# A change to a kernel

A Trainium2 kernel in Tile for eight cores. Each change is traced through the code before it is run; then its result is given, and at the end why.

## The inputs

From the reference program:

~~~python
D_MODEL = 1024
BATCH = 1
SEQ = 1024
DEPTH = 1
HEAD_DIM = 64
MIX_WIDTH = D_MODEL
A_HEADS = (MIX_WIDTH // 2) // HEAD_DIM
A_KV_HEADS = 2
A_GROUP = A_HEADS // A_KV_HEADS
B_HEADS = (MIX_WIDTH // 2) // HEAD_DIM
WINDOW = 128
BLOCK = 128
D_FF = 4 * D_MODEL
EPS = 1e-6
A_Q_W = A_HEADS * HEAD_DIM
A_KV_W = A_KV_HEADS * HEAD_DIM
B_W = B_HEADS * HEAD_DIM
IN_SPLITS = tuple(np.cumsum([A_Q_W, A_KV_W, A_KV_W, B_W, B_W, B_W]).tolist())
IN_WIDTH = A_Q_W + 2 * A_KV_W + 3 * B_W + B_HEADS
kernel_name = "hybrid_swa_sinks_fox_sqrelu"
_drawn_inputs = setup_float32
def setup_float32(seed: int = 0) -> dict:
    key = jax.random.key(0)
    ks = jax.random.split(key, 14)
    f32 = jnp.float32
    x = jax.random.normal(ks[0], (BATCH, SEQ, D_MODEL), f32)
    attn_norm_g = 1.0 + 0.02 * jax.random.normal(ks[1], (D_MODEL,), f32)
    w_in = jax.random.normal(ks[2], (D_MODEL, IN_WIDTH), f32) * D_MODEL ** -0.5
    b_forget = 2.0 + 0.5 * jax.random.normal(ks[3], (B_HEADS,), f32)
    q_norm_a = 1.0 + 0.02 * jax.random.normal(ks[4], (HEAD_DIM,), f32)
    k_norm_a = 1.0 + 0.02 * jax.random.normal(ks[5], (HEAD_DIM,), f32)
    sink_logits = 0.5 * jax.random.normal(ks[6], (A_HEADS,), f32)
    q_norm_b = 1.0 + 0.02 * jax.random.normal(ks[7], (HEAD_DIM,), f32)
    k_norm_b = 1.0 + 0.02 * jax.random.normal(ks[8], (HEAD_DIM,), f32)
    w_out = jax.random.normal(ks[9], (MIX_WIDTH, D_MODEL), f32) * MIX_WIDTH ** -0.5
    mlp_norm_g = 1.0 + 0.02 * jax.random.normal(ks[10], (D_MODEL,), f32)
    w_up = jax.random.normal(ks[11], (D_MODEL, D_FF), f32) * D_MODEL ** -0.5
    w_down = jax.random.normal(ks[12], (D_FF, D_MODEL), f32) * D_FF ** -0.5
    return {"x": x, "attn_norm_g": attn_norm_g, "w_in": w_in, "b_forget": b_forget,
            "q_norm_a": q_norm_a, "k_norm_a": k_norm_a, "sink_logits": sink_logits,
            "q_norm_b": q_norm_b, "k_norm_b": k_norm_b, "w_out": w_out,
            "mlp_norm_g": mlp_norm_g, "w_up": w_up, "w_down": w_down}
def setup_float32(seed=0):
    import zlib
    import numpy as np
    out = dict(_drawn_inputs(seed))
    spreads = {}
    factors = {'attn_norm_g': 4.898,
     'q_norm_a': 8.0,
     'k_norm_a': 8.0,
     'q_norm_b': 8.0,
     'k_norm_b': 8.0,
     'mlp_norm_g': 8.97,
     'sink_logits': 8.0}
    for name, (base, spread) in spreads.items():
        noise = np.random.default_rng([zlib.crc32(name.encode()), seed]).standard_normal(out[name].shape)
        drawn = base * np.exp(spread * noise) if base else spread * noise
        out[name] = __import__('jax').numpy.asarray(drawn.astype(out[name].dtype))
    for name, factor in factors.items():
        out[name] = (out[name] * factor).astype(out[name].dtype)
    return out
def setup_inputs():
    return {k: jnp.asarray(v).astype(jnp.bfloat16) for k, v in setup_float32(0).items()}
~~~

## The kernel

This version passes the check below. Lines that stand in the diff are not repeated here, as marked.

~~~python
import ml_dtypes
import numpy as np
import concourse.bass as bass
import concourse.tile as tile
from concourse import mybir
from concourse.kernels.custom_comms.operand import DstId, get_peer_info, remote_transfer
from concourse.libnrt import PhysicalAddress, logical_to_physical_core_id
F32 = mybir.dt.float32
BF = mybir.dt.bfloat16
FP = mybir.dt.float16
ALU = mybir.AluOpType
ACT = mybir.ActivationFunctionType
AX = mybir.AxisListType
P = 128
NB = 8
GROUPS = [list(range(8))]
NEG = -1.0e30
EPS = 1e-6
MANUAL = {mybir.EngineType.PE, mybir.EngineType.Activation, mybir.EngineType.DVE}
def input_shard_spec():
    return {}
def core_on_chip(arm, r):
    lg = arm.logical - arm.logical % 8 + r
    return PhysicalAddress.from_phys(logical_to_physical_core_id(lg, arm.node_id_4), node_id=arm.node_id_4)
def split_mask(mask):
    bits = [1 << b for b in range(16) if mask >> b & 1]
    n = len(bits) // 8
    return [sum(bits[g * n : (g + 1) * n]) for g in range(8)]
def tables():
    q = np.arange(P)[:, None]
    k = np.arange(P)[None, :]
    ident = np.eye(P, dtype=np.float32)
    causal = np.where(k <= q, 0.0, NEG).astype(np.float32)
    tri = (q <= k).astype(np.float32)
    ones = np.ones((P, P), np.float32)
    cst = np.concatenate([ident, causal, causal.T, tri, ones], 1)
    ab = np.zeros((8, P, 4 * P), np.float32)
    for h in range(8):
        s = 2.0 ** -(h + 1)
        diag = np.where(k <= q, -s * (q - k), NEG)
        prev = np.where(k > q, -s * (q + P - k), NEG)
        ab[h] = np.concatenate([prev, diag, prev.T, diag.T], 1)
    return cst.astype(ml_dtypes.bfloat16), ab.astype(ml_dtypes.bfloat16)
def kernel(tc, ins, outs):
# ... lines 45 to 50 stand in the diff
    x = ins["x"][0]
    w_in = ins["w_in"].rearrange("(c p) e -> p c e", p=P)
    w_out = ins["w_out"]
    w_up = ins["w_up"].rearrange("(c p) e -> p c e", p=P)
    w_down = ins["w_down"].rearrange("(c p) e -> p c e", p=P)
    out = outs[0][0]
    nc.scalar.preload_act_table_set("natural_log_exp_and_others")
    from contextlib import ExitStack
    with ExitStack() as st:
        cp = st.enter_context(tc.sbuf_pool(name="const", bufs=1))
        wp = st.enter_context(tc.sbuf_pool(name="wts", bufs=1))
        sp = st.enter_context(tc.sbuf_pool(name="work", bufs=2))
        ps = st.enter_context(tc.psum_pool(name="ps", bufs=1))
        xlo = wp.tile([P, 4, 1024], BF, name="xlo", tag="xlo")
        xhi = wp.tile([P, 4, 1024], BF, name="xhi", tag="wd1_2")
        xb = [(xlo if i < 4 else xhi)[:, i % 4, :] for i in range(NB)]
        cst = cp.tile([P, 5 * P], BF, name="cst")
# ... lines 68 to 77 stand in the diff
            for g in range(3):
# ... lines 79 to 97 stand in the diff
        sb = cp.tile([P, 2], BF, name="sb")
        for o, n in enumerate(("sink_logits", "b_forget")):
# ... lines 100 to 105 stand in the diff
        xown = cp.tile([P, 1024], BF, name="xown")
        nc.sync.dma_start(
            out=xown[:],
            in_=x.rearrange("(i r a) d -> r i a d", i=8, r=8)[bass.ds(pid_s, 1)].rearrange("o i a d -> (o i) a d"),
        )
        wo = wp.tile([P, 8, 1024], BF, name="wo")
        for j in range(4):
            for z in range(2):
                nc.sync.dma_start(
                    out=wo[64 * z : 64 * z + 64, 2 * j : 2 * j + 2, :],
                    in_=w_out[z * 512 + j * 128 : z * 512 + (j + 1) * 128, :].rearrange("(r p) e -> p r e", p=64),
                )
        wu = [wp.tile([P, 8, 512], BF, name=f"wu{j}", tag=f"wu{j}") for j in range(8)]
        for j in range(8):
            for c in range(0, 8, 2):
                nc.sync.dma_start(
                    out=wu[j][:, c : c + 2, :], in_=w_up[:, c : c + 2, j * 512 : (j + 1) * 512]
                )
        wd = [[wp.tile([P, 8, 512], BF, name=f"wd{h}_{j}", tag=f"wd{h}_{j}") for j in range(4)] for h in range(2)]
        for h in range(2):
            for j in range(4):
                for c in range(0, 8, 2):
                    nc.sync.dma_start(
                        out=wd[h][j][:, c : c + 2, :],
                        in_=w_down[:, j * 8 + c : j * 8 + c + 2, h * 512 : (h + 1) * 512],
                    )
        man = tc.manual_schedule(engines=MANUAL)
        st.enter_context(man)
        epsb = cp.tile([P, 1], F32, name="epsb")
# ... lines 135 to 145 stand in the diff
        idf = cp.tile([P, P], FP, name="idf")
        nc.vector.tensor_copy(idf[:], idb)
        g1f = cp.tile([P, 8], F32, name="g1f")
        nc.vector.tensor_copy(g1f[:], g1[:])
        win = cp.tile([P, 8, 385], FP, name="win", tag="win")
        def scale_win(cs):
            for c in cs:
                if c % 2 == 0:
                    nc.vector.tensor_scalar(
                        out=win[:, c, :], in0=wraw[:, c, 0:385], scalar1=g1f[:, c : c + 1], scalar2=None, op0=ALU.mult
                    )
                else:
                    nc.scalar.activation(
                        out=win[:, c, :], in_=wraw[:, c, 0:385], func=ACT.Copy, scale=g1f[:, c : c + 1]
                    )
        cmask = cst[:, P : 3 * P]
        tro = cp.tile([P, 2 * P], FP, name="tro")
        nc.gpsimd.tensor_copy(tro[:], cst[:, 3 * P : 5 * P])
        tri = tro[:, 0:P]
        ones = tro[:, P : 2 * P]
        sbf = cp.tile([P, 2], F32, name="sbf")
        nc.gpsimd.tensor_copy(sbf[:], sb[:])
        g2f = cp.tile([P, 8], F32, name="g2f")
        nc.gpsimd.tensor_copy(g2f[:], g2[:])
        tsrc = [cp.tile([P, 4, P], FP, name=f"tsrc{i}") for i in range(3)]
        maug = [cp.tile([P, 2, P], FP, name=f"maug{i}") for i in range(2)]
        es = [cp.tile([P, 2], F32, name=f"es{i}") for i in range(2)]
# ... lines 173 to 178 stand in the diff
        spsum = cp.tile([P, 1], F32, name="spsum")
        nc.gpsimd.memset(spsum[:], 0.0)
        recv = [cp.tile([64, 8, P], BF, name=f"recv{h}") for h in range(2)]
        S = {}
        R = {}
        def Tmm(i):
            S[i] = dict(tp=ps.tile([P, 8, P], BF, name="tp", tag="tp"))
            for c in range(8):
# ... lines 187 to 206 stand in the diff
        def J2(i):
            xT, sqx, pj = S[i]["xT"], S[i]["sqx"], S[i]["pj"]
            for c in range(6, 8):
                nc.tensor.matmul(pj[:, 0:385], xT[c], win[:, c, :], start=False, stop=(c == 7))
            for c in range(8):
# ... lines 212 to 259 stand in the diff
            nc.vector.scalar_tensor_tensor(
                out=spl[:], in0=b["z"][:], scalar=0.0, in1=b["a"][:], op0=ALU.min, op1=ALU.subtract
            )
            b["hl"] = hl = sp.tile([P, 4], FP, name="hl", bufs=3)
            nc.vector.tensor_copy(hl[:, 0:1], spl[:])
            nc.vector.tensor_tensor(out=hl[:, 1:2], in0=spl[:], in1=hl[:, 0:1], op=ALU.subtract)
            if i > 0:
                nc.gpsimd.tensor_copy(hl[:, 2:3], spsum[:])
                nc.gpsimd.tensor_tensor(out=hl[:, 3:4], in0=spsum[:], in1=hl[:, 2:3], op=ALU.subtract)
            nc.gpsimd.tensor_tensor(out=spsum[:], in0=spsum[:], in1=spl[:], op=ALU.add)
        def C(i):
            hl = S[i]["hl"]
            c1 = R["acc"][:, 130:131]
            nc.tensor.matmul(c1, tri, hl[:, 0:1], start=True, stop=False)
            nc.tensor.matmul(c1, tri, hl[:, 1:2], start=False, stop=(i == 0))
# ... lines 275 to 280 stand in the diff
            )
            nc.vector.scalar_tensor_tensor(
# ... lines 283 to 298 stand in the diff
            return [blks[a : a + 4] for a in range(0, len(blks), 4)], lo
        def S1(i, between=None):
            t0 = slice(i * P, (i + 1) * P)
            chs, lo = chunks(i)
# ... lines 303 to 322 stand in the diff
                        e = nA + len(bl)
                        nc.tensor.matmul(
                            s[:, (e - 1) * P : e * P], idb, cmask[:, 0:P], start=False, stop=True
                        )
                if nA:
                    nc.vector.reduce_max(mx[:, 3:4], s[:, 0 : nA * P], axis=AX.X)
                if bl:
                    nc.vector.reduce_max(mx[:, ci : ci + 1], s[:, nA * P : (nA + len(bl)) * P], axis=AX.X)
                    mb.append(ci)
                if ci == 0 and between:
                    between()
            mg = maug[i % 2]
            if len(mb) > 1:
                nc.vector.reduce_max(mx[:, mb[0] : mb[0] + 1], mx[:, mb[0] : mb[-1] + 1], axis=AX.X)
            nc.vector.tensor_scalar(
                out=mg[:, 1, 64:65], in0=mx[:, 3:4], scalar1=sbf[:, 0:1], scalar2=-1.0 / 64, op0=ALU.max, op1=ALU.mult
            )
            nc.vector.tensor_scalar(
                out=mg[:, 0, 64:65], in0=mx[:, mb[0] : mb[0] + 1], scalar1=-1.0 / 64, scalar2=None, op0=ALU.mult
            )
            S[i]["mg"] = mg
        def ES(i):
            nc.scalar.activation(
# ... lines 346 to 364 stand in the diff
                        nc.tensor.matmul(
# ... lines 366 to 376 stand in the diff
                S[i]["s2"].append((s, ch))
        def EX(i, ci):
            if i < 0 or ci >= len(S[i]["s2"]):
                return
            s, ch = S[i]["s2"][ci]
            p = sp.tile([P, 4, P], BF, name="p", bufs=6)
            nc.scalar.activation(out=p[:, 0 : len(ch), :], in_=s[:, 0 : len(ch), :], func=ACT.Exp)
            for b, tj in enumerate(ch):
                S[i]["p"][tj] = p[:, b, :]
        def PV(i):
            lo = 0 if i > 0 else 1
            pt = S[i]["p"]
            acc = R["acc"][:, 0:130].rearrange("p (g d) -> p g d", g=2)
            for s in range(lo, 2):
                nc.tensor.matmul(acc[:, 0, :], pt["A", s], vab[:, i - 1 + s, 1, :], start=(s == lo), stop=(s == 1))
            for j in range(i + 1):
                nc.tensor.matmul(acc[:, 1, :], pt["B", j], vab[:, j, 0, :], start=(j == 0), stop=(j == i))
            return acc
        def PN(i, acc):
            den = sp.tile([P, 2], F32, name="den")
            nc.vector.tensor_tensor(out=den[:], in0=acc[:, :, 64], in1=es[i % 2][:], op=ALU.add)
            nc.vector.reciprocal(den[:], den[:])
            mix = sp.tile([P, 2, 64], BF, name="mix")
            nc.vector.tensor_tensor(
                out=mix[:], in0=acc[:, :, 0:64], in1=den[:].unsqueeze(2).broadcast_to([P, 2, 64]), op=ALU.mult
            )
            del S[i]
            return mix
        def OPT(h):
            rT = ps.tile([P, 8, 64], BF, name="rT", tag="tp")
            for r in range(8):
                nc.tensor.transpose(rT[:, r, :], recv[h][:, r, :], idb[0:64, 0:64])
            mT = sp.tile([P, 8, 64], BF, name=f"mT{h}", tag="mT")
            nc.vector.tensor_copy(mT[:], rT[:])
            R["mT", h] = mT
        def OP(h, parts, tag, bufs):
            mT = R["mT", h]
            hs = slice(h * 64, h * 64 + 64)
            n = 8 // parts
            for z in range(parts):
                po = ps.tile([P, n, 64], F32, name="po", tag=tag, bufs=bufs)
                cs = slice(z * n, z * n + n)
                for c in range(n):
                    w = slice((z * n + c) * P, (z * n + c + 1) * P)
                    nc.tensor.matmul(po[:, c, :], xown[:, w], idb[:, hs], start=True, stop=False)
                    for r in range(8):
                        nc.tensor.matmul(po[:, c, :], wo[:, r, w], mT[:, r, :], start=False, stop=(r == 7))
                nc.vector.tensor_tensor(
                    out=R["hT"][:, h, cs, :], in0=po[:], in1=g2f[:, cs].unsqueeze(2).broadcast_to([P, n, 64]),
                    op=ALU.mult,
                )
# ... lines 428 to 434 stand in the diff
                        pu[:, f, :], wu[j][:, c, f * P : (f + 1) * P], R["hT"][:, h, c, :],
                        start=(c == 0), stop=(c == 7),
                    )
            rl = sp.tile([P, 4, 64], F32, name="rl", tag="rl", bufs=2)
            nc.scalar.activation(out=rl[:], in_=pu[:], func=ACT.Relu)
            nc.vector.scalar_tensor_tensor(
                out=R["hid"][:, j, :, h * 64 : h * 64 + 64], in0=pu[:], scalar=0.0, in1=rl[:],
                op0=ALU.max, op1=ALU.mult,
# ... lines 443 to 449 stand in the diff
            ssp = ps.tile([P, 512], F32, name="ssp", tag="acc")
            for c in range(8):
                nc.tensor.matmul(ssp[:, 0:1], R["sqT"][:, c, :], onesb[:], start=(c == 0), stop=(c == 7))
            r2 = sp.tile([P, 1], F32, name="r2")
            nc.vector.tensor_scalar(
                out=r2[:], in0=ssp[:, 0:1], scalar1=1.0 / 1024, scalar2=EPS, op0=ALU.mult, op1=ALU.add
            )
            nc.vector.reciprocal(r2[:], r2[:])
            R["r2"] = r2
        def send(i, acc):
            mix = PN(i, acc)
            h = i // 4
            incs[h] += cc.remote_dma_broadcast_einops(
                recv[h][16 * (i % 4) : 16 * (i % 4) + 16, :, :],
                mix[:].rearrange("p g d -> p (g d)"),
                remote_sem=cc.sems[h],
                rearrange="R (S a) f -> S a R f",
# ... lines 467 to 473 stand in the diff
            with tc.collective(replica_groups=GROUPS, shared_outs=[recv[0][:], recv[1][:]], sems=2) as cc:
                incs = [0, 0]
                Tmm(0)
                Tev(0)
# ... lines 478 to 492 stand in the diff
                        R["un"] += 1
# ... lines 494 to 527 stand in the diff
                        R["x1T"] = mid[:, 1, :].rearrange("p (c t) -> p c t", c=8)
                        R["sqT"] = mid[:, 2, :].rearrange("p (c t) -> p c t", c=8)
# ... lines 530 to 541 stand in the diff
                        S2(s - 3)
                        for ci in range(3):
                            EX(s - 3, ci)
# ... lines 545 to 556 stand in the diff
                        X1()
            tail = R["tail"]
            every = [wp.tile([P, 2, 8, 256], BF, name=f"every{h}", tag=f"wu{h}") for h in range(2)]
            for e in every:
# ... lines 561 to 567 stand in the diff
                            R["hid"][:, fb // 4, fb % 4, :],
                            wd[q // 2][fb // 8][:, fb % 8, (q % 2) * 256 : (q % 2) * 256 + 256],
                            start=(fb == 0), stop=(fb == 31),
                        )
                    yq = tail[:, 1, q * 256 : (q + 1) * 256]
                    nc.vector.scalar_tensor_tensor(
                        out=yq, in0=pd[:, 0:256], scalar=R["r2"][:], in1=tail[:, 0, q * 256 : (q + 1) * 256],
                        op0=ALU.mult, op1=ALU.add,
                    )
                    ev = every[q // 2][:, q % 2]
                    for arm in tc.SwitchCoreId([mybir.EngineType.Pool]):
                        rank = arm.logical % 8
                        base = core_on_chip(arm, 0)
                        peer = get_peer_info(arm.pa, base)
                        masks = split_mask(peer.peer_dma_mask)
                        c2.remote_dma_fused([
                            remote_transfer(
                                dst_ids=[DstId(rid=peer.peer_routing_id, pnc=peer.peer_pid)],
                                dma_engine_mask=masks[i],
                                remote_sem=c2.sems[q].sem,
                                src=yq[16 * i : 16 * i + 16, :],
                                dst=ev[16 * rank : 16 * rank + 16, i, :],
                            )
                            for i in range(8)
                        ])
                        if rank == 0:
                            n = 0
                            for r in range(8):
                                n += bin(get_peer_info(core_on_chip(arm, r), base).peer_dma_mask).count("1")
                            c2.wait_inc(c2.sems[q], n, acquire=[ev])
        ov = out.rearrange("(i p) d -> p i d", i=8)
        for q in range(4):
            nc.sync.dma_start(out=ov[:, :, q * 256 : (q + 1) * 256], in_=every[q // 2][:, q % 2])
~~~

## The check

Each version is built for the chip and then run in the instruction-level simulator with its race detector on. The run must end, and the outputs must be finite and agree with the reference within bounds. A version can fail by a data race, a semaphore race, a deadlock, NaN or inf, wrong values, a read of memory that it has not written, or a refusal by the build. The simulator fills memory that was never written with NaN and refuses most reads of bytes that still belong to an earlier tile. Tile gives a tile its slot at its first write; tiles of one tag take their slots in the order in which the code first writes them, while other ready work may be reordered; a deadlock over slots is found when the kernel is built.

## Change 1, to the kernel above

~~~diff
--- before.py
+++ after.py
@@ -45,6 +45,7 @@
     nc = tc.nc
     pid_s = nc.sync.partition_id()
     pid_g = nc.gpsimd.partition_id()
+    pid_a = nc.scalar.partition_id()
     cst_np, ab_np = tables()
     cst_d = nc.inline_tensor(cst_np, name="cst_tab")
     ab_d = nc.inline_tensor(ab_np, name="ab_tab")
@@ -68,10 +69,9 @@
         wraw = wp.tile([P, 8, 512], BF, name="wraw", tag="wd1_3")
         g1 = cp.tile([P, 8], BF, name="g1")
         nc.sync.dma_start(out=xb[0], in_=x[0:P, :])
-        nc.sync.dma_start(out=cst[:, 0:P], in_=cst_d[:, 0:P])
-        nc.sync.dma_start(out=g1[:], in_=ins["attn_norm_g"].rearrange("(c p) -> p c", p=P))
-        w_b = ins["w_in"][:, 768:2304].rearrange("(c p) (g h e) -> p c g h e", p=P, g=3, h=8)
-        w_kva = ins["w_in"][:, 512:768].rearrange("(c p) (g h e) -> p c g h e", p=P, g=2, h=2)
+        nc.scalar.dma_start(out=cst[:, 0:P], in_=cst_d[:, 0:P])
+        nc.scalar.dma_start(out=g1[:], in_=ins["attn_norm_g"].rearrange("(c p) -> p c", p=P))
+        nc.gpsimd.dma_start(out=wraw[:, :, 384:385], in_=w_in[:, :, bass.ds(2304 + pid_g, 1)])
         wslot = wraw[:, :, 0:384].rearrange("p c (g u e) -> p c g u e", g=3, u=2)
         for c0 in (0, 4):
             cs = slice(c0, c0 + 4)
@@ -79,19 +79,16 @@
                 nc.sync.dma_start(
                     out=wslot[:, cs, g, 0, :], in_=w_in[:, cs, bass.ds(768 + 512 * g + pid_s * 64, 64)]
                 )
+            nc.scalar.dma_start(out=wslot[:, cs, 0, 1, :], in_=w_in[:, cs, bass.ds(pid_a * 64, 64)])
             for g in range(2):
-                nc.sync.dma_start(
-                    out=wslot[:, cs, 1 + g, 1, :], in_=w_in[:, cs, bass.ds(512 + 128 * g + (pid_s // 4) * 64, 64)]
+                nc.scalar.dma_start(
+                    out=wslot[:, cs, 1 + g, 1, :], in_=w_in[:, cs, bass.ds(512 + 128 * g + (pid_a // 4) * 64, 64)]
                 )
-            nc.sync.dma_start(out=wslot[:, cs, 0, 1, :], in_=w_in[:, cs, bass.ds(pid_s * 64, 64)])
             if c0 == 0:
                 nc.sync.dma_start(out=xb[1], in_=x[P : 2 * P, :])
-                nc.sync.dma_start(out=wraw[:, :, 384:385], in_=w_in[:, :, bass.ds(2304 + pid_s, 1)])
         for i in range(2, NB):
             nc.sync.dma_start(out=xb[i], in_=x[i * P : (i + 1) * P, :])
-        gq = cp.tile([64, 4], BF, name="gq")
-        for o, n in enumerate(("q_norm_b", "q_norm_a", "k_norm_b", "k_norm_a")):
-            nc.gpsimd.dma_start(out=gq[:, o : o + 1], in_=ins[n].rearrange("(p o) -> p o", o=1))
+        gq = cp.tile([P, 4, 64], BF, name="gq")
         nc.gpsimd.dma_start(out=cst[:, P:], in_=cst_d[:, P:])
         abm = cp.tile([P, 4 * P], BF, name="abm")
         nc.gpsimd.dma_start(out=abm[:], in_=ab_d[bass.ds(pid_g, 1), :, :].rearrange("o p f -> (o p) f"))
@@ -100,6 +97,10 @@
             nc.gpsimd.dma_start(
                 out=sb[:, o : o + 1],
                 in_=ins[n][bass.ds(pid_g, 1)].rearrange("(o f) -> o f", o=1).broadcast_to([P, 1]),
+            )
+        for o, n in enumerate(("q_norm_b", "q_norm_a", "k_norm_b", "k_norm_a")):
+            nc.gpsimd.dma_start(
+                out=gq[:, o, :], in_=ins[n].rearrange("(o f) -> o f", o=1).broadcast_to([P, 64])
             )
         g2 = cp.tile([P, 8], BF, name="g2")
         nc.gpsimd.dma_start(out=g2[:], in_=ins["mlp_norm_g"].rearrange("(c p) -> p c", p=P))
@@ -135,11 +136,7 @@
         nc.vector.memset(epsb[:], EPS)
         onesb = cp.tile([P, 1], BF, name="onesb")
         nc.vector.memset(onesb[:], 1.0)
-        kT = cp.tile([P, 2, 1024], FP, name="kT")
-        qT = cp.tile([P, 2, 1024], FP, name="qT")
-        nc.vector.memset(qT[64:67, 0, :], 64.0)
-        nc.vector.memset(qT[64:67, 1, :], 0.0)
-        nc.vector.memset(qT[64:65, 0, :], 0.0)
+        qkT = cp.tile([P, 4, 1024], FP, name="qkT")
         vab = cp.tile([P, NB, 2, 65], BF, name="vab")
         nc.vector.memset(vab[:, :, :, 64:65], 1.0)
         idb = cst[:, 0:P]
@@ -173,6 +170,7 @@
         for i in range(3):
             nc.gpsimd.memset(tsrc[i][:], 0.0)
             nc.gpsimd.memset(tsrc[i][:, 2:4, 64:65], 64.0)
+            nc.gpsimd.memset(tsrc[i][:, 0:1, 65:67], 64.0)
         for i in range(2):
             nc.gpsimd.memset(maug[i][:], 0.0)
             nc.gpsimd.memset(es[i][:], 0.0)
@@ -187,20 +185,16 @@
                 nc.tensor.transpose(S[i]["tp"][:, c, :], xb[i][:, c * P : (c + 1) * P], idb)
         def Tev(i):
             tp = S[i]["tp"]
-            xa = sp.tile([P, 4, P], BF, name="xa", bufs=3)
-            xc = sp.tile([P, 4, P], BF, name="xc", bufs=3)
-            nc.vector.tensor_copy(xa[:], tp[:, 0:4, :])
-            nc.scalar.copy(xc[:], tp[:, 4:8, :])
-            sqa = sp.tile([P, 4, P], BF, name="sqa", bufs=3)
-            sqc = sp.tile([P, 4, P], BF, name="sqc", bufs=3)
-            nc.gpsimd.tensor_tensor(out=sqa[:], in0=xa[:], in1=xa[:], op=ALU.mult)
-            nc.gpsimd.tensor_tensor(out=sqc[:], in0=xc[:], in1=xc[:], op=ALU.mult)
-            S[i].update(
-                xT=[(xa if c < 4 else xc)[:, c % 4, :] for c in range(8)],
-                sqx=[(sqa if c < 4 else sqc)[:, c % 4, :] for c in range(8)],
-            )
+            xT = sp.tile([P, 8, P], BF, name="xT", bufs=3)
+            if i < 2:
+                nc.vector.tensor_copy(xT[:], tp[:])
+            else:
+                nc.scalar.copy(xT[:], tp[:])
+            sqx = sp.tile([P, 8, P], BF, name="sqx", bufs=2)
+            nc.gpsimd.tensor_tensor(out=sqx[:], in0=xT[:], in1=xT[:], op=ALU.mult)
+            S[i].update(xT=[xT[:, c, :] for c in range(8)], sqx=[sqx[:, c, :] for c in range(8)])
         def J1(i):
-            pj = ps.tile([P, 512], F32, name="pj", tag="pj", bufs=2)
+            pj = ps.tile([P, 512], F32, name="pj", tag="pj")
             S[i]["pj"] = pj
             for c in range(6):
                 nc.tensor.matmul(pj[:, 0:385], S[i]["xT"][c], win[:, c, :], start=(c == 0), stop=False)
@@ -212,48 +206,50 @@
                 nc.tensor.matmul(pj[:, 400:401], sqx[c], onesb[:], start=(c == 0), stop=(c == 7))
         def N1(i):
             b = S[i]
-            pj = b["pj"]
+            b["pjs"] = pj = sp.tile([P, 401], F32, name="pjs")
+            nc.scalar.copy(pj[:], b["pj"][:, 0:401])
             b["r"] = r = sp.tile([P, 1], F32, name="r")
             nc.scalar.activation(out=r[:], in_=pj[:, 400:401], func=ACT.Ln, scale=1.0 / 1024, bias=epsb[:])
+            b["sq"] = sq = sp.tile([P, 256], F32, name="sq")
+            nc.scalar.activation(out=sq[:], in_=pj[:, 0:256], func=ACT.Square)
+            nc.scalar.activation(out=r[:], in_=r[:], func=ACT.Exp, scale=-0.5)
+            b["pg"] = pg = sp.tile([P, 256], F32, name="pg")
+            nc.gpsimd.tensor_tensor(out=pg[:], in0=pj[:, 0:256], in1=gain[:], op=ALU.mult)
+            nc.gpsimd.tensor_scalar(
+                out=vab[:, i, :, 0:64], in0=pj[:, 256:384].rearrange("p (g d) -> p g d", g=2),
+                scalar1=r[:], scalar2=None, op0=ALU.mult,
+            )
+        def N2(i):
+            b = S[i]
+            pj = b["pjs"]
             b["v"] = v = sp.tile([P, 1], F32, name="v")
             nc.vector.tensor_scalar(
                 out=v[:], in0=pj[:, 400:401], scalar1=64 * EPS / 1024, scalar2=64 * EPS * EPS,
                 op0=ALU.mult, op1=ALU.add,
             )
-            b["sq"] = sq = sp.tile([P, 256], F32, name="sq")
-            nc.scalar.activation(out=sq[:], in_=pj[:, 0:256], func=ACT.Square)
-            nc.scalar.activation(out=r[:], in_=r[:], func=ACT.Exp, scale=-0.5)
-        def N2(i):
-            b = S[i]
             b["rs"] = rs = sp.tile([P, 4], F32, name="rs")
             nc.vector.tensor_reduce(
                 out=rs[:], in_=b["sq"][:].rearrange("p (g d) -> p g d", g=4), axis=AX.X, op=ALU.add
             )
             b["z"] = z = sp.tile([P, 1], F32, name="z")
             nc.vector.tensor_scalar(
-                out=z[:], in0=b["pj"][:, 384:385], scalar1=b["r"][:], scalar2=sbf[:, 1:2], op0=ALU.mult, op1=ALU.add
+                out=z[:], in0=pj[:, 384:385], scalar1=b["r"][:], scalar2=sbf[:, 1:2], op0=ALU.mult, op1=ALU.add
             )
         def N3(i):
             b = S[i]
             rs = b["rs"]
             nc.scalar.activation(out=rs[:], in_=rs[:], func=ACT.Ln, bias=b["v"][:])
+            b["a"] = a = sp.tile([P, 1], F32, name="a")
+            nc.scalar.activation(out=a[:], in_=b["z"][:], func=ACT.Abs)
             nc.scalar.activation(out=rs[:], in_=rs[:], func=ACT.Exp, scale=-0.5)
+            nc.scalar.activation(out=a[:], in_=a[:], func=ACT.Exp, scale=-1.0)
+            nc.scalar.activation(out=a[:], in_=a[:], func=ACT.Ln, bias=1.0)
             nc.vector.tensor_tensor(
                 out=tsrc[i % 3][:, :, 0:64],
-                in0=b["pj"][:, 0:256].rearrange("p (g d) -> p g d", g=4),
+                in0=b["pg"][:].rearrange("p (g d) -> p g d", g=4),
                 in1=rs[:].unsqueeze(2).broadcast_to([P, 4, 64]),
                 op=ALU.mult,
             )
-        def N4(i):
-            b = S[i]
-            b["a"] = a = sp.tile([P, 1], F32, name="a")
-            nc.scalar.activation(out=a[:], in_=b["z"][:], func=ACT.Abs)
-            nc.scalar.activation(out=a[:], in_=a[:], func=ACT.Exp, scale=-1.0)
-            nc.scalar.activation(
-                out=vab[:, i, :, 0:64], in_=b["pj"][:, 256:384].rearrange("p (g d) -> p g d", g=2),
-                func=ACT.Copy, scale=b["r"][:],
-            )
-            nc.scalar.activation(out=a[:], in_=a[:], func=ACT.Ln, bias=1.0)
         def N5(i):
             b = S[i]
             spl = sp.tile([P, 1], F32, name="spl")
@@ -275,6 +271,8 @@
             if i > 0:
                 nc.tensor.matmul(c1, ones, hl[:, 2:3], start=False, stop=False)
                 nc.tensor.matmul(c1, ones, hl[:, 3:4], start=False, stop=True)
+        def CE(i):
+            c1 = R["acc"][:, 130:131]
             ts = tsrc[i % 3]
             nc.vector.tensor_scalar(
                 out=ts[:, 2, 65:66], in0=c1, scalar1=-1.0 / 64, scalar2=None, op0=ALU.mult
@@ -283,16 +281,12 @@
                 out=ts[:, 2, 66:67], in0=c1, scalar=-1.0 / 64, in1=ts[:, 2, 65:66], op0=ALU.mult, op1=ALU.subtract
             )
         def Q(i):
-            t0 = slice(i * P, (i + 1) * P)
             ts = tsrc[i % 3]
-            tq = R["tqm"]
+            R["tq"] = tq = ps.tile([P, 4, P], FP, name="tq", tag="tq")
             for s in range(4):
                 nc.tensor.transpose(tq[:, s, :], ts[:, s, :], idf[:])
-            nc.vector.tensor_copy(kT[0:67, :, t0], tq[0:67, 2:4, :])
-            for s in range(2):
-                nc.scalar.activation(
-                    out=qT[0:64, s, t0], in_=tq[0:64, s, :], func=ACT.Copy, scale=R["gqf"][:, s : s + 1]
-                )
+        def QE(i):
+            nc.vector.tensor_copy(qkT[0:67, :, i * P : (i + 1) * P], R["tq"][0:67, :, :])
         def chunks(i):
             lo = 0 if i > 0 else 1
             blks = [("A", s) for s in range(lo, 2)] + [("B", j) for j in range(i + 1)]
@@ -303,20 +297,20 @@
             mx = sp.tile([P, 4], F32, name="mx")
             mb = []
             for ci, ch in enumerate(chs):
-                s = ps.tile([P, 512], F32, name="s", tag="s", bufs=3)
+                s = ps.tile([P, 512], F32, name="s", tag="s", bufs=4)
                 nA = sum(1 for t, _ in ch if t == "A")
                 bl = [j for t, j in ch if t == "B"]
                 if nA:
                     a0 = (i - 1 + lo) * P
                     nc.tensor.matmul(s[:, 0 : nA * P], idb, abm[:, lo * P : 2 * P], start=True, stop=False)
                     nc.tensor.matmul(
-                        s[:, 0 : nA * P], qT[0:67, 1, t0], kT[0:67, 1, a0 : (i + 1) * P], start=False, stop=True
+                        s[:, 0 : nA * P], qkT[0:67, 1, t0], qkT[0:67, 3, a0 : (i + 1) * P], start=False, stop=True
                     )
                 if bl:
                     b0, b1 = bl[0], bl[-1]
                     has_d = b1 == i
                     nc.tensor.matmul(
-                        s[:, nA * P : (nA + len(bl)) * P], qT[0:67, 0, t0], kT[0:67, 0, b0 * P : (b1 + 1) * P],
+                        s[:, nA * P : (nA + len(bl)) * P], qkT[0:67, 0, t0], qkT[0:67, 2, b0 * P : (b1 + 1) * P],
                         start=True, stop=not has_d,
                     )
                     if has_d:
@@ -346,19 +340,21 @@
                 out=es[i % 2][:, 0:1], in_=maug[i % 2][:, 1, 64:65], func=ACT.Exp, scale=64.0, bias=sbf[:, 0:1]
             )
         def M(i):
-            t0 = slice(i * P, (i + 1) * P)
             mg = maug[i % 2]
-            tm = R["tqm"][:, 4:6, :]
             for s in range(2):
-                nc.tensor.transpose(tm[:, s, :], mg[:, s, :], idf[:])
-            nc.vector.tensor_copy(qT[64:65, :, t0], tm[64:65, :, :])
+                nc.tensor.matmul(R["acc"][:, 256 + s * P : 384 + s * P], mg[:, s, :], idf[:], start=True, stop=True)
+        def ME(i):
+            nc.vector.tensor_copy(
+                qkT[64:65, 0:2, i * P : (i + 1) * P],
+                R["acc"][64:65, 256:512].rearrange("p (s t) -> p s t", s=2),
+            )
         def S2(i):
             t0 = slice(i * P, (i + 1) * P)
             chs, lo = chunks(i)
             S[i]["p"] = {}
             S[i]["s2"] = []
             for ci, ch in enumerate(chs):
-                s = ps.tile([P, 4, P], F32, name="s2", tag="s", bufs=3)
+                s = ps.tile([P, 4, P], F32, name="s2", tag="s", bufs=4)
                 for b, (t, j) in enumerate(ch):
                     if t == "A":
                         kb = i - 1 + j
@@ -366,11 +362,11 @@
                             s[:, b, :], idb, abm[:, (2 + j) * P : (3 + j) * P], start=True, stop=False
                         )
                         nc.tensor.matmul(
-                            s[:, b, :], kT[0:67, 1, kb * P : (kb + 1) * P], qT[0:67, 1, t0], start=False, stop=True
+                            s[:, b, :], qkT[0:67, 3, kb * P : (kb + 1) * P], qkT[0:67, 1, t0], start=False, stop=True
                         )
                     else:
                         nc.tensor.matmul(
-                            s[:, b, :], kT[0:67, 0, j * P : (j + 1) * P], qT[0:67, 0, t0], start=True, stop=(j < i)
+                            s[:, b, :], qkT[0:67, 2, j * P : (j + 1) * P], qkT[0:67, 0, t0], start=True, stop=(j < i)
                         )
                         if j == i:
                             nc.tensor.matmul(s[:, b, :], idb, cmask[:, P : 2 * P], start=False, stop=True)
@@ -428,7 +424,7 @@
                 nc.scalar.copy(R["x1T"][:, cs, hs], po[:])
                 nc.scalar.activation(out=R["sqT"][:, cs, hs], in_=po[:], func=ACT.Square)
         def U(h, j, tag):
-            pu = ps.tile([P, 4, 64], F32, name="pu", tag=tag, bufs=2 if tag == "pj" else 1)
+            pu = ps.tile([P, 4, 64], F32, name="pu", tag=tag)
             for f in range(4):
                 for c in range(8):
                     nc.tensor.matmul(
@@ -443,7 +439,7 @@
             )
         def X1():
             R["tail"] = tail = wp.tile([P, 8, 1024], BF, name="tail", tag="wo")
-            xt = ps.tile([P, 8, P], BF, name="xt", tag="tqm")
+            xt = ps.tile([P, 8, P], BF, name="xt", tag="tq")
             for c in range(8):
                 nc.tensor.transpose(xt[:, c, :], R["x1T"][:, c, :], idb)
             nc.vector.tensor_copy(tail[:, 0, :], xt[:].rearrange("p c d -> p (c d)"))
@@ -467,7 +463,7 @@
             )
             if i in (3, 7):
                 cc.wait_inc(cc.sems[h], incs[h], acquire=[recv[h][:]])
-        utags = ["pj", "pj"]
+        utags = ["pj", "tp"]
         def U0(j):
             U(0, j, utags[j % 2])
         if True:
@@ -478,15 +474,15 @@
                 scale_win(range(4))
                 Tmm(1)
                 Tev(1)
-                gqf = cp.tile([64, 2], F32, name="gqf")
+                gain = cp.tile([P, 256], F32, name="gain")
+                nc.gpsimd.memset(gain[:, 128:256], 1.0)
                 nc.vector.scalar_tensor_tensor(
-                    out=gqf[:], in0=gq[:, 0:2], scalar=8.0, in1=gq[:, 2:4], op0=ALU.mult, op1=ALU.mult
+                    out=gain[:, 0:128].rearrange("p (g d) -> p g d", g=2),
+                    in0=gq[:, 0:2, :], scalar=8.0, in1=gq[:, 2:4, :], op0=ALU.mult, op1=ALU.mult,
                 )
-                R["gqf"] = gqf
                 scale_win(range(4, 8))
                 def banks():
                     R["acc"] = ps.tile([P, 512], F32, name="acc", tag="acc")
-                    R["tqm"] = ps.tile([P, 6, P], FP, name="tqm", tag="tqm")
                 def fill(n):
                     for _ in range(n):
                         U0(R["un"])
@@ -494,34 +490,36 @@
                 R["un"] = 0
                 ok = lambda i: 0 <= i < NB
                 for s in range(12):
-                    if s < 11:
-                        banks()
+                    banks()
                     if ok(s):
                         J1(s)
+                        J2(s)
+                    if ok(s - 1):
+                        N3(s - 1)
+                        N5(s - 1)
+                    if ok(s - 3):
+                        ES(s - 3)
+                    if ok(s):
+                        N1(s)
+                    if s >= 9:
+                        fill(1)
                     if ok(s - 4):
                         acc = PV(s - 4)
-                    if ok(s - 1):
-                        N3(s - 1)
-                        N4(s - 1)
+                    if ok(s - 2):
+                        C(s - 2)
+                    if ok(s - 3):
+                        M(s - 3)
+                    if ok(s - 2):
+                        CE(s - 2)
+                    if ok(s - 3):
+                        ME(s - 3)
                     if ok(s - 4):
                         send(s - 4, acc)
                     if s == 11:
                         break
-                    if ok(s - 1):
-                        N5(s - 1)
-                    if ok(s - 3):
-                        ES(s - 3)
-                    if ok(s):
-                        J2(s)
-                        N1(s)
-                    if ok(s - 2):
-                        C(s - 2)
-                    if s >= 9:
-                        fill(1)
-                    if ok(s - 3):
-                        M(s - 3)
                     if s + 2 < NB:
                         Tmm(s + 2)
+                        Tev(s + 2)
                     if s == 7:
                         mid = cp.tile([P, 3, 1024], BF, name="mid", tag="win")
                         R["hT"] = mid[:, 0, :].rearrange("p (h c t) -> p h c t", h=2, c=8)
@@ -530,12 +528,12 @@
                         R["hid"] = wp.tile([P, 8, 4, P], BF, name="hid", tag="xlo")
                     if s == 8:
                         OPT(0)
+                    if ok(s - 2):
+                        Q(s - 2)
                     if ok(s):
                         N2(s)
-                    if s + 2 < NB:
-                        Tev(s + 2)
                     if ok(s - 2):
-                        Q(s - 2)
+                        QE(s - 2)
                     if s >= 9:
                         fill(1)
                     if ok(s - 3):
@@ -545,12 +543,12 @@
                     if s == 8:
                         OP(0, 1, "tp", 1)
                     if ok(s - 2):
-                        S1(s - 2)
+                        S1(s - 2, None)
                     if s >= 9:
                         fill(1)
                 fill(8 - R["un"])
                 OPT(1)
-                OP(1, 2, "s", 3)
+                OP(1, 2, "s", 4)
                 for j in range(8):
                     U(1, j, utags[j % 2])
                     if j == 2:
@@ -561,7 +559,7 @@
                 nc.gpsimd.memset(e[:], 0.0)
             with tc.collective(replica_groups=GROUPS, shared_outs=[e[:] for e in every], sems=4) as c2:
                 for q in range(4):
-                    pd = ps.tile([P, 512], F32, name="pd", tag="s", bufs=3)
+                    pd = ps.tile([P, 512], F32, name="pd", tag="s", bufs=4)
                     for fb in range(32):
                         nc.tensor.matmul(
                             pd[:, 0:256],
~~~

### Trace

1. Hunks in order.
- `pid_a` is added. The `cst[:, 0:P]`, `g1` and second-head `wslot` loads move to the scalar queue, and the forget column `wraw[:, :, 384:385]` to gpsimd.
- `gq` becomes `[P, 4, 64]`, broadcast to all partitions.
- `kT`/`qT` merge into `qkT [P, 4, 1024]`. The `qT` memsets go; `tsrc[i][:, 0:1, 65:67]` is set to 64.
- `Tev` makes one `xT` (3 slots) and one `sqx` (2 slots). `pj` drops from 2 slots to 1.
- `N1` copies `pj` to SBUF `pjs [P, 401]`. `pg` and the `vab` write run on gpsimd. `N4` is folded into other stages.
- `CE`, `QE` and `ME` are split off. `tq` is its own tile. `M` becomes a matmul into `acc[:, 256:512]`.
- `s` goes from 3 to 4 slots. `utags` becomes `["pj", "tp"]`. `gain` replaces `gqf`. The step loop is reordered, and `banks()` also runs at step 11.

2. Do the PSUM banks fit? `tp` is 8·128·2 = 2 KiB, one bank. `pj` is one, `s` is four, `acc` is one. `tq` is 4·128·2 = 1 KiB, and `xt` under the same tag is 2 KiB, so one bank. 1+1+4+1+1 = 8. Every printed `s` user passes 4 (`s`, `s2`, `pd`, and `OP(1, 2, "s", 4)`), so the pool fits exactly.

3. Loads. `wslot[:, cs, 0, 1, :]` is columns 64:128 of the 384, from `pid_a * 64`, the A-query head. `1 + g` takes `512 + 128 * g + (pid_a // 4) * 64`, the same sources as the removed lines. Column 384 uses `2304 + pid_g`, one element per partition and chunk. All bytes `0:385` of `wraw` that `scale_win` reads have a writer.

4. Gains. `gq` slots are qB, qA, kB, kA. `gain[:, 0:128]` is 8·q·k gain per head dimension, and `gain[:, 128:256]` is 1.0. `pg = pj * gain` scales only the q groups; the k groups stay normalised. The squares still come from ungained `pj[:, 0:256]`, so the norm is unchanged. `gain` is written before the first `N1(0)`. The algebra equals the old scale in `Q`.

5. Constant rows of `qkT`. `tsrc` is zeroed, columns 64 of groups 2 and 3 are 64, and columns 65:67 of group 0 are 64. After `QE`, qB has row 64 = 0 and rows 65, 66 = 64; qA has zeros; kB has 64 and the two forget parts; kA has 64, 0, 0. These are the values of the removed memsets. `S1(i)` sees row 64 = 0, and `ME(i)` fills it one step later, before `S2(i)`. `N3` writes only `0:64`, so the constants survive reuse of `tsrc[i % 3]`. The suspicion of lost rows finds no support.

6. The `acc` bank. On PE the order in a step is `PV`, `C`, `M`; each group ends before the next starts. The Trainium skill (PSUM) says a first matmul clears the written bits of the bank over its quadrants but not the data, so PV's sums and `c1` remain readable after `M`. Middle trip s = 5: `PV(1)` writes 0:130, `C(3)` writes 130, `M(2)` writes 256:512, then `CE(3)`, `ME(2)` and `PN(1)` read. DVE readers follow the PE writers in program order, and Tile serialises two engines within a bank. `M` uses fp16 operands with fp32 output, legal, and `mg.T @ I` puts column 64 in partition 64. At s = 11 a new `acc` is made and `PV(7)` writes it before `send(7, acc)`.

7. Slots over time. `pj(s)` needs the previous `pj` released. Its last readers are `N1(s-1)`'s scalar copy only, since `b["pjs"]` serves the rest, and that copy stands earlier in code. `sqx(s+2)` takes the slot of `sqx(s)`, last read by `J2(s)` earlier in the step. `xT` has three slots. Fills at s = 9, 10, 11 count 3+3+1 = 7, then `fill(8 - R["un"])` gives the eighth; `pu` under `tp` follows `po` of `OP(0)`, evacuated in order. No cycle appears.

8. GpSimd operands. `pg` and `vab` read `pjs`, `gain` and `r`, all SBUF, so the PSUM ban for that engine is respected. `r` is complete before the `vab` write because its `ACT.Exp` precedes it in trace order.

9. What does the new `pjs` copy read? The line is `nc.scalar.copy(pj[:], b["pj"][:, 0:401])`, 401 contiguous fp32 columns. The writers of `b["pj"]` are `J1` and `J2`: `pj[:, 0:385]` from `win[:, c, :]`, whose width is 385, and `pj[:, 400:401]` from `onesb`. Columns 385 to 399, fifteen of them, have no writer in either function.

10. Does anything else fill that gap? First trip, s = 0: `pj` holds the first data in its tag. No memset of it is printed, and the elided lines inside `J1`/`J2` are bounded: between the printed `J1` matmul and `J2` the diff shows whole context with `Tmm` and `Tev` before it, and the `J2` loop body ends at the 400:401 matmul. The removed code read only slices of it: `0:256`, `256:384`, `384:385`, `400:401`. So the gap was harmless before and is read now. `start=True` clears bits over the whole bank but writes no data there, as the PSUM page says: bytes not written keep their old data.

11. Middle and last trips, s = 4 and s = 7: the bank is reused by later `pj` tiles with the same writers, so the gap is still unwritten. `U` under `pj` comes only from s = 9. Every trip reads it.

12. Consequence. The simulator has NaN in those fifteen columns on all 128 partitions. If the copy went through, they would land in `pjs[:, 385:400]`. Later readers take `0:256`, `256:384`, `384:385` and `400:401`, so the NaN reaches no output. The fault is the read itself, which the check names as a failure: memory the version has not written.

13. Weighing. Ordering, banks, constant rows and slots held. The copy over columns 385 to 399 is certain, on every schedule, and occurs at `N1(0)`, before any output. It should be met first as a read of unwritten PSUM; if the simulator labels it by value, it would appear as NaN on the way. The forecast is a failure by an unwritten read, with a smaller chance that an unused gap goes unnoticed.

Verdict before the run: it reads memory that it has not written, or goes out of bounds (chance of passing: 14 in 100).

### Result

The version was refused by the build.

~~~text
ValueError: Not enough space for pool "work" with 28.34375 kb per partition, max_allocated=0 in MemoryType.SB. There was 24.9375 kb per partition left
Pool allocated at kernel.py:80
~~~

## Trying a fix

The build refuses the SBUF pool "work": it needs 28.34375 kb per partition and 24.9375 kb is left, so 3488 bytes are missing. With each row rounded up to 32 bytes, the printed `sp` tiles give exactly 29024 bytes. The change adds `pjs`, 401 fp32 values or 1632 bytes in each of two slots, and two 1024-byte `pg` slots; `gain` and the wider `gq` take 1472 more in "const". A repair must return 3488 bytes. `J1(s)` and `J2(s)` precede `Tev(s + 2)`, so two `xT` slots suffice. `N2(s - 1)` ends the use of `pjs` before `N1(s)`, so one suffices. Step 9 already found the second fault: columns 385 to 399 are copied unwritten. Putting the sum of squares in column 385 closes that gap. Together these return 2048 + 1696 = 3744 bytes and keep the new pipeline.

~~~diff
--- before.py
+++ after.py
@@ -186,5 +186,5 @@
         def Tev(i):
             tp = S[i]["tp"]
-            xT = sp.tile([P, 8, P], BF, name="xT", bufs=3)
+            xT = sp.tile([P, 8, P], BF, name="xT", bufs=2)
             if i < 2:
                 nc.vector.tensor_copy(xT[:], tp[:])
@@ -204,11 +204,11 @@
                 nc.tensor.matmul(pj[:, 0:385], xT[c], win[:, c, :], start=False, stop=(c == 7))
             for c in range(8):
-                nc.tensor.matmul(pj[:, 400:401], sqx[c], onesb[:], start=(c == 0), stop=(c == 7))
+                nc.tensor.matmul(pj[:, 385:386], sqx[c], onesb[:], start=(c == 0), stop=(c == 7))
         def N1(i):
             b = S[i]
-            b["pjs"] = pj = sp.tile([P, 401], F32, name="pjs")
-            nc.scalar.copy(pj[:], b["pj"][:, 0:401])
+            b["pjs"] = pj = sp.tile([P, 386], F32, name="pjs", bufs=1)
+            nc.scalar.copy(pj[:], b["pj"][:, 0:386])
             b["r"] = r = sp.tile([P, 1], F32, name="r")
-            nc.scalar.activation(out=r[:], in_=pj[:, 400:401], func=ACT.Ln, scale=1.0 / 1024, bias=epsb[:])
+            nc.scalar.activation(out=r[:], in_=pj[:, 385:386], func=ACT.Ln, scale=1.0 / 1024, bias=epsb[:])
             b["sq"] = sq = sp.tile([P, 256], F32, name="sq")
             nc.scalar.activation(out=sq[:], in_=pj[:, 0:256], func=ACT.Square)
@@ -225,5 +225,5 @@
             b["v"] = v = sp.tile([P, 1], F32, name="v")
             nc.vector.tensor_scalar(
-                out=v[:], in0=pj[:, 400:401], scalar1=64 * EPS / 1024, scalar2=64 * EPS * EPS,
+                out=v[:], in0=pj[:, 385:386], scalar1=64 * EPS / 1024, scalar2=64 * EPS * EPS,
                 op0=ALU.mult, op1=ALU.add,
             )
~~~

The pool falls to 25280 bytes against 25536 available, leaving 256. Every reader of a reused `xT` or `pjs` slot stands before its next writer, so no slot cycle is expected. The copy now reads 386 columns, all written: 0 to 384 by the projection and 385 by the sum of squares. The reordered steps have never been built or run, so a hidden race, an SBUF need outside the printed tiles or a numerical fault remains possible, but the traced order supports a pass. Chance of passing: 82 in 100.

The patched version passed the check.

The run confirms that the smaller pool fits and that the order holds in the simulator; the patched version was not run on a chip. The patch cures the fault by freeing space. It gives up the third `xT` slot and the overlap from a second `pjs` slot, and keeps the rest of the change. More room could come from `sq` and `pg`, each dead before the next `N1`. The move to column 385 was not tested alone, so step 9's fault is not proven by a run.

## Why change 1 failed

The rule comes from the build's message: a pool must fit, with all its slots, in what the pools before it leave. Before the change the work tiles asked for 25760 bytes and 27008 were left, so 1248 were spare by this count. Merging the `xa`, `xc`, `sqa` and `sqc` tiles, with two `sqx` slots where the squares had three, paid back 2048 bytes, less than the change added elsewhere.

On a chip. The build refuses this version, so no program exists and nothing reaches a chip.

The trace in hindsight. No step added up SBUF. Step 2 summed PSUM banks only, and step 7 counted slots without bytes and left out those of `pg` and `pjs`, both new at the pool's default of two slots. No step weighed whether merging four tiles into `xT` and `sqx` paid for the growth; with `sqx` at two slots it returns 2048 bytes against 6784 added elsewhere.

The sum could be formed. The weights hold 152 KiB and the printed constants about 31 KiB, so of the roughly 208 KiB that the Trainium skill's SBUF page calls usable about 25 KiB remain, less than the work tiles need. Step 13's claim that slots held therefore covered reuse order only.

The printed lines support the gap that steps 9 to 12 name, but the build stopped before any run could meet it. Step 13's forecast that this read would be the failure met was therefore wrong. The patched version no longer has the gap, so its pass does not show what the read would have done.

To carry over. When a change adds or widens SBUF tiles or changes their slot counts, add up all pools in bytes, the largest tile of each tag times its slots with 32-byte rounding; tiles merged elsewhere may not pay for the growth.
